# A change to a kernel

A Trainium2 kernel in Tile. Each change is traced through the code before it is run; then its result is given, and at the end why.

## The inputs

From the reference program:

~~~python
D_MODEL = 1024
BATCH = 1
SEQ = 512
DEPTH = 2
N_A = DEPTH // 2
N_B = DEPTH - N_A
PLE_DIM = 256
RWKV_HEAD = 64
RWKV_HEADS = D_MODEL // RWKV_HEAD
DECAY_LORA = 64
ICLR_LORA = 64
GN_EPS = 64e-5
DIFF_HEAD = 64
DIFF_HEADS = D_MODEL // (2 * DIFF_HEAD)
ROPE_DIMS = DIFF_HEAD // 4
ROPE_THETA = 500000.0
Q_BLOCK = 128
NORM_EPS = 1e-6
SUBLN_EPS = 1e-5
kernel_name = 'yoco_rwkv7_diffattn_sandwich_ple'
_drawn_inputs = setup_inputs
def setup_inputs(seed: int = 0) -> dict:
    key = jax.random.key(seed)
    ks = iter(jax.random.split(key, 32))
    D, f32 = D_MODEL, jnp.float32
    nrm = lambda shape, scale: jax.random.normal(next(ks), shape, f32) * scale
    gain = lambda shape: 1.0 + nrm(shape, 0.02)
    return {
        'x': nrm((BATCH, SEQ, D), 1.0),
        'p': nrm((DEPTH, BATCH, SEQ, PLE_DIM), 1.0),
        'norm_pre': gain((DEPTH, D)),
        'norm_post': gain((DEPTH, D)),
        'a_mu': jax.random.uniform(next(ks), (N_A, 6, D), f32),
        'a_w_in': nrm((N_A, 4, D, D), D ** -0.5),
        'a_w0': jax.random.uniform(next(ks), (N_A, D), f32, -6.0, 1.0),
        'a_w1': nrm((N_A, D, DECAY_LORA), D ** -0.5),
        'a_w2': nrm((N_A, DECAY_LORA, D), 0.1),
        'a_a0': nrm((N_A, D), 0.5),
        'a_a1': nrm((N_A, D, ICLR_LORA), D ** -0.5),
        'a_a2': nrm((N_A, ICLR_LORA, D), 0.5 * ICLR_LORA ** -0.5),
        'a_k_k': 1.0 + nrm((N_A, D), 0.1),
        'a_k_a': 1.0 + nrm((N_A, D), 0.1),
        'a_r_k': nrm((N_A, RWKV_HEADS, RWKV_HEAD), 0.1),
        'a_lnx_g': gain((N_A, D)),
        'a_lnx_b': nrm((N_A, D), 0.02),
        'a_w_out': nrm((N_A, D, D), D ** -0.5),
        'kv_norm': gain((D,)),
        'kv_w': nrm((D, 2 * D), D ** -0.5),
        'b_w_in': nrm((N_B, D, 2 * D), D ** -0.5),
        'b_lambda': nrm((N_B, 4, DIFF_HEAD), 0.1),
        'b_subln': gain((N_B, 2 * DIFF_HEAD)),
        'b_w_out': nrm((N_B, D, D), D ** -0.5),
        'ple_w': nrm((DEPTH, PLE_DIM, D), PLE_DIM ** -0.5),
        'ple_gate': nrm((DEPTH, D, D), D ** -0.5),
        'ple_norm': gain((DEPTH, D)),
    }
def setup_inputs(seed=0):
    import zlib
    import numpy as np
    out = dict(_drawn_inputs(seed))
    spreads = {}
    factors = {'norm_post': 3.214,
     'a_lnx_g': 3.786,
     'a_lnx_b': 3.379,
     'kv_norm': 3.918,
     'b_subln': 7.176,
     'ple_norm': 3.329}
    for name, (base, spread) in spreads.items():
        noise = np.random.default_rng([zlib.crc32(name.encode()), seed]).standard_normal(out[name].shape)
        drawn = base * np.exp(spread * noise) if base else spread * noise
        out[name] = jnp.asarray(drawn.astype(out[name].dtype))
    for name, factor in factors.items():
        out[name] = (out[name] * factor).astype(out[name].dtype)
    return out
~~~

## The kernel

This version passes the check below. Parts that the changes do not touch are left out, as marked.

~~~python
import math
from contextlib import ExitStack
import concourse.bass as bass
import concourse.tile as tile
from concourse import mybir
from concourse._compat import with_exitstack
F32 = mybir.dt.float32
F32R = mybir.dt.float32r
AF = mybir.ActivationFunctionType
ALU = mybir.AluOpType
AX = mybir.AxisListType
PSUM = bass.MemoryType.PSUM
P = 128
D = 1024
S = 512
NT = D // P
NB = S // P
CH = 64
NC = S // CH
HN = 64
PLE = 256
DECAY = math.exp(-0.5)
GN_EPS = 64e-5
# ... lines 24 to 28 left out
class Streams:
# ... lines 30 to 34 left out
    def add(self, gen, prio=5, t=0.0):
        x = [gen, t, t, next(gen, None), prio, (None, 0.0)]
        self.st.append(x)
        self.st.sort(key=lambda y: y[4])
        return x
    def settle(self, x):
        fresh = False
        while x[3] is not None and x[3][0] in ("set", "wait", "take", "free", "spawn"):
# ... lines 43 to 63 left out
    def run(self, until=None):
        while True:
            while any([self.settle(x) for x in list(self.st)]):
                pass
            self.st = [x for x in self.st if x[3] is not None]
            if not self.st or (until and all(x[3] is None for x in until)):
                return
            best = None
            for x in self.st:
                if x[3][0] not in ("wait", "take"):
                    eng = x[3][0].rstrip("!")
                    lat = 0.0 if x[5][0] == eng == "PE" else x[5][1]
                    t = max(x[1] + lat, self.clock.get(eng, 0.0))
                    if best is None or t < best[0]:
                        best = (t, x)
            assert best, [(x[0].__name__, x[3]) for x in self.st] + [(k_, len(v)) for k_, v in self.slots.items()]
            t, x = best
            step, weight = x[3]
            eng = step.rstrip("!")
            self.clock[eng] = t + weight
            lat = self.LATENCY.get(eng, 0.15)
            x[2] = max(x[2], t + weight + lat)
            if step == eng:
                x[1], x[5] = t + weight, (eng, lat)
            x[3] = next(x[0], None)
class Core:
    def __init__(self, tc, ctx):
        self.tc, self.nc = tc, tc.nc
        self.uid = 0
        self.const = ctx.enter_context(tc.tile_pool(name="const", bufs=1))
    def name(self, tag):
        self.uid += 1
        return f"{tag}_{self.uid}"
    def tile(self, pool, shape, tag, dt=F32, bufs=None):
        kw = {} if bufs is None else {"bufs": bufs}
        return pool.tile(shape, dt, name=self.name(tag), tag=tag, **kw)
def bc(ap, shape):
    return ap.to_broadcast(shape)
@with_exitstack
def yoco_kernel(ctx: ExitStack, tc: tile.TileContext, I, out, dbg=None):
    nc = tc.nc
    k = Core(tc, ctx)
    cp = k.const
    T = k.tile
# ... lines 108 to 114 stand in the diff
    ring = ctx.enter_context(pool("ring"))
    wlp = ctx.enter_context(pool("wl"))
    hp = ctx.enter_context(pool("hp"))
# ... lines 118 to 125 stand in the diff
        return T(ring, shape, "R", dt, bufs=N_R)
    def RAW(shape):
        return T(wlp, shape, "RAW", F32, bufs=N_RAW)
    def WL(shape, dt=F32R):
        return T(wlp, shape, "WL", dt, bufs=N_W)
    def WH(shape, dt=F32R):
        return T(wlp, shape, "WH", dt, bufs=N_WH)
    def HT(shape, dt=F32):
        return T(hp, shape, "H", dt, bufs=N_H)
    sc = Streams(dict(NBUF, R=N_R, RAW=N_RAW, H=N_H, WL=N_W, WH=N_WH))
    manual = tc.manual_schedule(engines={e.engine for e in (nc.tensor, nc.vector, nc.scalar, nc.gpsimd)})
    manual.__enter__()
    def cload(name, shape, p=cp, eng=None):
        t = T(p, shape, name)
        (eng or nc.sync).dma_start(t, I[name])
        return t
    vec = cload("vec", [P, NVEC, NT], eng=nc.gpsimd)
    ident = cload("ident", [P, P], eng=nc.gpsimd)
# ... lines 144 to 150 left out
    def rsqrt(pl, ssum, scale, eps, n, tag):
        m = T(pl, [P, n], tag + "m", bufs=4)
        r = T(pl, [P, n], tag + "r", bufs=4)
        yield "DVE", 0.1
        nc.vector.tensor_scalar(m, ssum, scale, eps, ALU.mult, ALU.add)
        yield "Pool", 0.35 + 0.15 * n
        nc.gpsimd.tensor_tensor(r, m, half[:, :n], ALU.pow)
        return r
    def mm3(ps, ah, al, bh, bl, first=True, last=True):
        nc.tensor.matmul(ps, ah, bh, start=first, stop=False)
        nc.tensor.matmul(ps, ah, bl, start=False, stop=False)
        nc.tensor.matmul(ps, al, bh, start=False, stop=last)
    W, wants = {}, []
    def want(key, src, shape, hi="R", eng="DVE", scale=None, after=None):
        wants.append((key, src, shape, hi, eng, scale, after))
    def w_load():
        for key, src, shape, _, _, _, after in wants:
            if after is not None:
                yield "wait", after
# ... lines 170 to 175 left out
        for key, _, shape, hp_, eng, scale, _ in wants:
# ... lines 177 to 184 left out
                (nc.vector if eng == "DVE" else nc.gpsimd).tensor_sub(lo, f, hi.bitcast(F32))
# ... lines 186 to 196 left out
    def want_t(key, src, halves, scale=None, after=None):
# ... lines 198 to 200 left out
    def want_f(key, src, eng="DVE"):
        for e in range(NT):
            want((key, e), src[e], [P, NT, P], "WH", eng)
    def dense_t(key, hf, act, evac, order=range(NB), ready=None, prio=1):
        for n, tb in enumerate(order):
# ... lines 206 to 222 left out
    def dense_f(key, act, ready, evac, prio=1):
        for e in range(NT):
            yield "wait", ("W", key, e)
            yield "take", "pd", 1
            wh, wl = W[key, e]
            ps = bank("pd")
            for d in range(NT):
                if e == 0:
                    yield "wait", ready + (d // 2,)
                yield "PE", 0.65
                mm3(ps, wh[:, d, :], wl[:, d, :], *act(d), d == 0, d == NT - 1)
            yield "free", "WL", 1
            yield "free", "WH", 1
            yield "spawn", evac(e, ps), prio
# ... lines 237 to 245 stand in the diff
        yield "DMA", 2.0
        nc.sync.dma_start(xt[tb], I["x"][tb])
        yield "take", "R", 1
        sq = R([P, D])
        ss = T(small, [P, 1], "ss")
        yield "ACT", 0.95
# ... lines 252 to 260 stand in the diff
            yield "take", "pw", 1
            ps = bank("pw")
            if d % 2 == 0:
                yield "take", "R", 2
                xh.append(R([P, 2, S]))
                dx.append(R([P, 2, S]))
            for tb in range(NB):
# ... lines 268 to 277 stand in the diff
        nc.scalar.activation(x_, ps, AF.Copy, scale=vcol(V_G, d))
        yield "free", "pw", 1
        yield "DVE", 0.7
        nc.vector.tensor_sub(y_[:, 1:], x_[:, 0 : S - 1], x_[:, 1:])
# ... lines 282 to 314 stand in the diff
        return h[:, d % 2, :], l[:, d % 2, :]
# ... lines 316 to 324 stand in the diff
        yield "DMA", 1.4
        nc.sync.dma_start(w1, I["w1a1"])
        yield "DVE", 1.1
        nc.vector.tensor_mul(
            m1.rearrange("p d (c e) -> p d c e", c=2),
            w1.rearrange("p d (c e) -> p d c e", c=2),
            bc(vec[:, V_MU + 4 : V_MU + 6, :].rearrange("p c d -> p d c").unsqueeze(3), [P, NT, 2, 64]),
        )
        yield "take", "pS", 1
        ps = bank("pS")
        for d in range(NT):
            yield "wait", ("xh", d)
            yield "PE", 1.71
            nc.tensor.matmul(ps, w1[:, d, :], xh[d // 2][:, d % 2, :], start=(d == 0), stop=False)
            nc.tensor.matmul(ps, m1[:, d, :], dx[d // 2][:, d % 2, :], start=False, stop=(d == NT - 1))
        yield "free", "R", 2
        yield "take", "H", 1
        t = HT([P, S])
        yield "ACT", 0.9
# ... lines 344 to 355 stand in the diff
        nc.sync.dma_start(raw, I["w2a2"])
        yield "ACT", 0.95
        nc.scalar.copy(h, raw)
        yield "Pool", 2.1
        nc.gpsimd.tensor_sub(l, raw, h.bitcast(F32))
        yield "free", "R", 1
        w2.append((h, l))
        yield "set", ("lora",)
    vmean = T(cp, [P, NB, 16], "vmean")
    def v_evac(hf, tb, ps, bank_="pd"):
        tv = ps.rearrange("p (h v) -> p h v", v=HN)
        sm = vmean[:, tb, 8 * hf : 8 * hf + 8]
        yield "DVE", 0.6
        nc.vector.tensor_reduce(sm, tv, AX.X, ALU.add)
# ... lines 370 to 381 left out
    def v_first():
# ... lines 383 to 385 left out
        ps = [bank(t) for t in tags]
        for d in range(NT):
            yield "wait", ("mix", "v", d // 2)
# ... lines 389 to 391 left out
            for tb in range(NB):
                yield "PE", 0.65
                mm3(ps[tb], *v_act(d, tb), wh[:, d % 2, :], wl[:, d % 2, :], d == 0, d == NT - 1)
            if d % 2 == 1:
                yield "free", "WL", 1
                yield "free", "R", 1
        for tb in range(NB):
            yield "spawn", v_evac(0, tb, ps[tb], tags[tb]), 1
# ... lines 400 to 416 stand in the diff
        yield "DVE", 0.4
        nc.vector.tensor_scalar(der[:, 0, :], vec[:, V_W0, :], 0.5, None, ALU.mult)
        nc.vector.tensor_scalar(der[:, 1, :], vec[:, V_A0, :], 0.5, None, ALU.mult)
        nc.vector.tensor_scalar(der[:, 2, :], vec[:, V_KA, :], 0.5, None, ALU.mult)
        nc.vector.tensor_scalar(der[:, 3, :], vec[:, V_KA, :], -0.5, 1.0, ALU.mult, ALU.add)
    def v4(ap):
        return ap.rearrange("p (a b j) -> p a b j", b=2, j=CH)
    def v2(ap):
        return ap.rearrange("p (a b) -> p a b", b=P)
    DA = {}
    def decay(i):
        esl = slice(i * P, (i + 1) * P)
        yield "take", "H", 4
        pf, pi, ta, sq = HT([P, NC, 65]), HT([P, NC, CH]), HT([P, S]), HT([P, S])
        DA[i] = (pf, pi, ta, sq)
        yield "take", "pA", 1
# ... lines 433 to 439 stand in the diff
        nc.scalar.activation(
            pf[:, :, 1:], psw.rearrange("p (c j) -> p c j", j=CH), AF.Tanh, scale=0.5, bias=der[:, 0, i : i + 1]
        )
        yield "free", "pA", 1
# ... lines 444 to 450 stand in the diff
        nc.scalar.activation(ta, psa, AF.Tanh, scale=0.5, bias=der[:, 1, i : i + 1])
        yield "free", "pA", 1
        fl = pf.rearrange("p c j -> p (c j)")
        yield "DVE", 0.65
        nc.vector.tensor_tensor_scan(fl, scanm, fl, 0.0, ALU.mult, ALU.add)
        yield "ACT", 0.5
        nc.scalar.activation(pi, pf[:, :, 1:], AF.Exp, scale=0.5 * DECAY)
        yield "ACT", 0.5
        nc.scalar.activation(pf, pf, AF.Exp, scale=-0.5 * DECAY)
        yield "DVE!", 0.08
        nc.vector.tensor_copy(pcall[:, :, i], pf[:, :, 64])
        yield "set", ("decay", i)
    def decays():
        yield "wait", ("lora",)
        for i in range(NT):
            yield from decay(i)
    def k_evac(i, pk):
# ... lines 468 to 473 left out
        A, B = ar[:, :, 1:3, :], bk[:, :, 1:3, :]
        A2, B2 = (t.rearrange("p a b j -> p a (b j)") for t in (A, B))
        yield "ACT!", 0.48
        nc.scalar.activation(sq, pk, AF.Square, scale=vcol(V_KK, i))
        yield "take", "pS", 1
        pn = bank("pS")
        yield "ACT", 0.48
        nc.scalar.activation(A, v4(pk), AF.Copy, scale=vcol(V_KK, i))
        yield "PE!", 0.3
        for tb in range(NB):
            nc.tensor.matmul(pn[:, 2 * tb : 2 * tb + 2], sq[:, tb * P : (tb + 1) * P], hsel, start=True, stop=True)
        yield "DVE", 0.6
        nc.vector.scalar_tensor_tensor(B2, v2(ta), 1.0, A2, ALU.add, ALU.mult)
        yield "DVE", 0.34
        nc.vector.tensor_scalar(ta, ta, der[:, 2, i : i + 1], der[:, 3, i : i + 1], ALU.mult, ALU.add)
# ... lines 489 to 501 stand in the diff
        yield "ACT!", 0.48
        nc.scalar.activation(cb, bc(c2.unsqueeze(3), [P, NB, 2, HN]), AF.Copy, scale=-1.0)
        piv = pi.rearrange("p (a b) j -> p a b j", b=2)
        pfv = pf.rearrange("p (a b) j -> p a b j", b=2)
        yield "DVE", 0.6
        nc.vector.scalar_tensor_tensor(
            B2, B2, 0.5, pi.rearrange("p (a b) j -> p a (b j)", b=2), ALU.mult, ALU.mult
        )
        yield "take", "pS", 1
        pcb = bank("pS")
        yield "PE!", 0.45
        for tb in range(NB):
            nc.tensor.transpose(pcb[:, tb * P : (tb + 1) * P], cb[:, tb], ident)
        yield "DVE", 0.6
# ... lines 516 to 529 stand in the diff
        nc.gpsimd.tensor_mul(rr, rr, pfv[:, :, :, 1:65])
        yield "free", "pS", 1
        yield "free", "H", 4
        yield "set", ("key", i)
    def k_proj():
        yield from dense_f("k", lambda d: mix_at("k", d), ("mix", "k"), k_evac)
        yield "free", "R", 8
    for tb in range(NB):
        sc.add(x_in(tb), 0)
    sc.add(derive(), 1)
    sc.add(x_norm(), 1)
    sc.add(lora(), 2)
    sc.add(mix(2, "v"), 2)
# ... lines 543 to 655 stand in the diff
        yield "DVE", 1.14
        nc.vector.transpose(nb, bc(na.rearrange("p h t -> p t h").unsqueeze(2), [P, 32, 2, 16]))
        yield "free", "H", 1
        xs, tmp = HT([P, 32, 16]), HT([P, 31, 16])
        yield "Pool!", 1.0
        nc.gpsimd.tensor_copy(xs, eye32)
        for s_ in range(31):
            m, w = 31 - s_, s_ // 2 + 1
            yield "DVE", 0.07 + 0.00105 * m * w
            nc.vector.tensor_mul(
                tmp[:, 0:m, 0:w], bc(xs[:, s_ : s_ + 1, 0:w], [P, m, w]), bc(nb[:, s_ + 1 : 32, s_ : s_ + 1], [P, m, w])
# ... lines 667 to 674 left out
        nc.vector.transpose(xr, bc(xs.unsqueeze(3), [P, 32, 16, 2]))
        yield "free", "H", 1
        yield "take", "H", 2
        x32, xT = HT([P, 16, 32]), HT([P, 16, 32])
        xv = x32.rearrange("p h t -> p t h")
        yield "DVE", 0.4
        nc.vector.tensor_scalar(xv, xr[:, :, 0, :], rowm[:, 0:1], None, ALU.mult)
        yield "DVE", 0.66
        nc.vector.scalar_tensor_tensor(xv, xr[:, :, 1, :], rowm[:, 1:2], xv, ALU.mult, ALU.add)
# ... lines 684 to 782 stand in the diff
            if c_ > 0:
                yield "PE", 0.86
                for ii in range(4):
                    nc.tensor.matmul(
                        pA[:, ii * P : (ii + 1) * P],
                        AR[4 * g + ii][:, cq, 2 * par : 2 * par + 2, :],
                        S_[:, ii, :],
                        start=(ii == 0),
                        stop=False,
                        skip_group_check=True,
                    )
            yield "PE", 0.86
            for n, (ii, hh) in enumerate(heads):
# ... lines 796 to 802 stand in the diff
                )
            yield "take", "H", 1
            gt = HT([P, 512])
            yield "Pool!", 0.5
            nc.gpsimd.memset(gt[Y], 0.0)
            yield "ACT", 0.48
            nc.scalar.copy(gt[U], pA[U])
# ... lines 810 to 820 stand in the diff
                pS = bank("pS")
                yield "PE", 0.86
                for ii in range(4):
# ... lines 824 to 830 stand in the diff
                pv = pS.rearrange("p (a b) -> p a b", b=P)
            yield "PE!", 0.86
            for n, (ii, hh) in enumerate(heads):
# ... lines 834 to 840 stand in the diff
                )
            if c_ < NC - 1:
                for hh in range(2):
                    hs = slice(hh * HN, hh * HN + HN)
                    sv, qv = S_[hs, :, hs], pv[hs, :, hs]
                    if c_ > 0:
                        yield "DVE!", 0.33
                        nc.vector.tensor_add(sv, sv, qv)
                        qv = sv
                    yield "DVE" if hh else "DVE!", 0.33
# ... lines 851 to 867 stand in the diff
            yield "wait", ("gate", 4 * g + e)
        gsl = slice(g * 512, g * 512 + 512)
        yield "take", "R", 1
        f = R([P, 2, S])
        w = f[:, 0]
        gt = f[:, 1].rearrange("p (a b) -> p a b", b=P)
        yield "DMA!", 0.7
        nc.sync.dma_start(w, vcD[cq, :, gsl])
        yield "DMA", 0.7
        nc.sync.dma_start(gt, gD[4 * g : 4 * g + 4, :, cq * P : (cq + 1) * P].rearrange("e p t -> p e t"))
        wg = w.rearrange("p (h v) -> p h v", v=HN)
        bb = bon[:, cq, 4 * g : 4 * g + 4, :].rearrange("p a b -> p (a b)").unsqueeze(2)
        yield "Pool", 1.0
# ... lines 881 to 885 left out
        yield "PE", 0.45
        for x in range(4):
            nc.tensor.transpose(pb_[:, x * P : (x + 1) * P], w[:, x * P : (x + 1) * P], ident)
# ... lines 889 to 894 left out
        yield "free", "pw", 1
        yield "Pool!", 1.0
        nc.gpsimd.tensor_mul(wf, wf, gt)
        yield "ACT", 0.8
# ... lines 899 to 915 stand in the diff
        pt = bank("pw")
# ... lines 917 to 922 stand in the diff
        yield "DVE", 0.6
        nc.vector.tensor_mul(flat(z), pt, f[:, 1])
        yield "free", "pw", 1
# ... lines 926 to 928 left out
        if cq not in zF:
            zF[cq] = None
            yield "take", "R", 2
            zF[cq] = [R([P, NT, P], F32R) for _ in range(2)]
            yield "set", ("zF", cq)
        yield "wait", ("zF", cq)
        hi, lo = (t[:, 4 * g : 4 * g + 4] for t in zF[cq])
        yield "ACT", 0.48
        nc.scalar.copy(hi, z)
# ... lines 938 to 965 stand in the diff
        for hf in range(2):
            want(("plw", l, hf), I["ple_w"][l, hf], ROW)
    want_ple(0)
    want_t("plg0", I["ple_gate0"], (0, 1))
    LAYER1 = [("kv", 0), ("kv", 2), ("b", 0), ("b", 2), ("kv", 1), ("kv", 3), ("b", 1), ("b", 3)]
    for key, hf in LAYER1:
        want_t(key, I["kv_w" if key == "kv" else "b_w_in"], (hf,), V_GKV if key == "kv" else V_G1)
    want_ple(1)
    want_t("out1", I["b_w_out"], (0, 1))
    want_t("plg1", I["ple_gate1"], (0, 1))
    sums = {(l, n): T(cp, [P, NB, 2], f"ss{l}{n}") for l in range(2) for n in ("y", "z")}
    gains, hs, hF, pe = {}, {}, {}, {}
# ... lines 978 to 998 left out
    def to_f(src):
        yield "take", "R", 2
        hi, lo = R([P, NT, P], F32R), R([P, NT, P], F32R)
        for g in range(2):
            yield "take", "pw", 1
            pt = bank("pw")
# ... lines 1005 to 1108 left out
    def f_act(parts, key=()):
# ... lines 1110 to 1124 left out
    def rope_evac(dst, key):
        def f(hf, tb, ps):
# ... lines 1127 to 1143 left out
            pt = bank("pw")
# ... lines 1145 to 1166 left out
        nc.scalar.activation(t, ps, AF.Tanh, scale=0.5)
# ... lines 1168 to 1173 left out
        for n, (key, hf) in enumerate(LAYER1):
# ... lines 1175 to 1203 left out
    def heads_(par):
        yield "wait", ("lam",)
        for hg, qb in units:
# ... lines 1207 to 1218 left out
            for x in (par, par + 2):
# ... lines 1220 to 1257 left out
                pt = bank("pw")
# ... lines 1259 to 1278 left out
    def unit_end(hg, qb):
# ... lines 1280 to 1304 left out
        pt = bank("pw")
# ... lines 1306 to 1315 left out
        yield "set", ("oF", hg, qb)
    def attn_done():
        for hg in range(2):
            for qb in range(NB):
                yield "wait", ("oF", hg, qb)
            yield "free", "R", 8
    def trunk():
        yield from layer_end(0, f_act(zF), z_ready, I["x"], 8)
        yield from layer1_proj()
        yield from layer_end(
            1, lambda d, tb: tuple(oF[d // 4, tb][:, n, d % 4, :] for n in range(2)),
            lambda tb: [("oF", hg, tb) for hg in range(2)], hD, 8,
        )
# ... lines 1329 to 1335 stand in the diff
    sind = cload("sind", [P, NB, 8], lp)
    cmask = cload("cmask", [P, S], lp)
    lq, lpq, le = T(lp, [P, 4, HN], "lq"), T(lp, [P, 2, HN], "lpq"), T(lp, [P, 2], "le")
    nlam, subl = T(lp, [P, 1], "nlam"), T(lp, [P, 1], "subl")
    sc.add(lam_(), 3)
    for par in range(2):
        sc.add(heads_(par), 4)
    sc.add(attn_done(), 0)
    def late():
        yield "wait", ("dense", "b", 3)
        yield "spawn", gain("post1"), 5
        yield "spawn", ple(1), 10
    sc.add(late(), 0)
# ... lines 1349 to 1351 left out
def _consts():
# ... lines 1353 to 1363 left out
    sc = np.ones((NC, 65), f)
# ... lines 1365 to 1369 left out
    hs = np.zeros((P, 2), f)
# ... lines 1371 to 1424 left out
def kernel(**inputs):
# ... lines 1426 to 1431 left out
    I = {
# ... lines 1433 to 1440 left out
~~~

## The check

Each version is built for the chip and then run in the instruction-level simulator with its race detector on. The run must end, and the outputs must be finite and agree with the reference within bounds. A version can fail by a data race, a semaphore race, a deadlock, NaN or inf, wrong values, a read of memory that it has not written, or a refusal by the build. The simulator fills memory that was never written with NaN and refuses most reads of bytes that still belong to an earlier tile. Tile gives a tile its slot at its first write; tiles of one tag take their slots in the order in which the code first writes them, while other ready work may be reordered; a deadlock over slots is found when the kernel is built.

## Change 1, to the kernel above

~~~diff
--- before.py
+++ after.py
@@ -108,7 +108,7 @@
     def pool(name, bufs=1, **kw):
         return tc.tile_pool(name=name, bufs=bufs, **kw)
     dram = ctx.enter_context(pool("dram", space=bass.MemoryType.DRAM))
-    N_R, N_RAW, N_W, N_WH, N_H = 33, 3, 5, 3, 8
+    N_R, N_RAW, N_W, N_WH, N_H = 30, 3, 5, 3, 11
     gD = dram.tile([NT, P, S], F32, name="gD")
     vcD = dram.tile([NB, P, D], F32, name="vcD")
     hD = dram.tile([NB, P, D], F32, name="hD")
@@ -118,8 +118,8 @@
     small = ctx.enter_context(pool("small", 4))
     pp = ctx.enter_context(pool("psum", space=PSUM))
     NBUF = {"pd": 2, "pw": 2, "pA": 2, "pS": 2}
-    pac = pool("pa", side="right")
-    pa = pac.__enter__()
+    axc = pool("ax", side="right")
+    ax = axc.__enter__()
     def bank(tag):
         return T(pp, [P, 512], tag, bufs=NBUF[tag])
     def R(shape, dt=F32):
@@ -237,9 +237,9 @@
         yield "set", ("dense", key)
     want_t("v", I["w_v"], (0, 1))
     want_f("r", I["w_r"], "Pool")
+    want_f("g", I["w_g"], "Pool")
     want_f("k", I["w_k"], "Pool")
-    want_f("g", I["w_g"])
-    xt, xh, dx, dg = [None] * NB, [], [], [None] * NB
+    xt, xh, dx, dg = [None] * NB, [], [], []
     def x_in(tb):
         yield "take", "R", 1
         xt[tb] = R([P, D])
@@ -252,9 +252,13 @@
         nc.scalar.activation(sq, xt[tb], AF.Square, accum_out=ss)
         yield "free", "R", 1
         r = yield from rsqrt(small, ss, 1.0 / D, EPS, 1, "rs")
-        dg[tb] = T(pa, [P, P], f"dg{tb}")
+        if tb == 0:
+            yield "take", "R", 1
+            dg.append(R([P, NB, P]))
+            yield "set", ("diag",)
+        yield "wait", ("diag",)
         yield "DVE", 0.15
-        nc.vector.tensor_scalar(dg[tb], ident, r, None, ALU.mult)
+        nc.vector.tensor_scalar(dg[0][:, tb], ident, r, None, ALU.mult)
         yield "set", ("dg", tb)
     def x_norm():
         for d in range(NT):
@@ -268,10 +272,10 @@
                 yield "wait", ("dg", tb)
                 yield "PE", 0.3
                 nc.tensor.matmul(
-                    ps[:, tb * P : (tb + 1) * P], xt[tb][:, d * P : (d + 1) * P], dg[tb], start=True, stop=True
+                    ps[:, tb * P : (tb + 1) * P], xt[tb][:, d * P : (d + 1) * P], dg[0][:, tb], start=True, stop=True
                 )
             yield "spawn", x_evac(d, ps), 0
-        yield "free", "R", 4
+        yield "free", "R", 5
     def x_evac(d, ps):
         x_, y_ = xh[d // 2][:, d % 2, :], dx[d // 2][:, d % 2, :]
         yield "ACT", 0.57
@@ -282,33 +286,30 @@
         nc.vector.tensor_scalar(y_[:, 0:1], x_[:, 0:1], -1.0, None, ALU.mult)
         yield "set", ("xh", d)
     mixes = {}
-    def mix(c, key, do_split=True, after=None):
+    def mix(c, key, after=None):
         mixes[key] = []
         for j in range(4):
             yield "wait", ("xh", 2 * j)
             yield "wait", ("xh", 2 * j + 1)
             if after is not None:
                 yield "wait", after
-            yield "take", "R", 1 + do_split
-            l = R([P, 2, S], F32R if do_split else F32)
-            h = R([P, 2, S], F32R) if do_split else None
+            yield "take", "R", 2
+            h, l = R([P, 2, S], F32R), R([P, 2, S], F32R)
             for u in range(2):
-                if do_split:
-                    yield "take", "H", 1
-                m = HT([P, S]) if do_split else l[:, u, :]
+                yield "take", "H", 1
+                m = HT([P, S])
                 yield "DVE", 0.6
                 nc.vector.scalar_tensor_tensor(
                     m, dx[j][:, u, :], vcol(V_MU + c, 2 * j + u), xh[j][:, u, :], ALU.mult, ALU.add
                 )
-                if do_split:
-                    yield "ACT", 0.48
-                    nc.scalar.copy(h[:, u, :], m)
-                    yield "DVE!", 0.6
-                    nc.vector.tensor_sub(l[:, u, :], m, h[:, u, :].bitcast(F32))
-                    yield "free", "H", 1
+                yield "ACT", 0.48
+                nc.scalar.copy(h[:, u, :], m)
+                yield "DVE!", 0.6
+                nc.vector.tensor_sub(l[:, u, :], m, h[:, u, :].bitcast(F32))
+                yield "free", "H", 1
             mixes[key].append((h, l))
             yield "set", ("mix", key, j)
-            if key == "g":
+            if key == "k":
                 yield "free", "R", 2
     def mix_at(key, d):
         h, l = mixes[key][d // 2]
@@ -316,9 +317,7 @@
     def then_free(gen, n):
         yield from gen
         yield "free", "R", n
-    lrh = T(pa, [P, S], "lrh", F32R)
-    lrl = T(pa, [P, S], "lrl", F32R)
-    w2 = []
+    w2, lr = [], []
     def lora():
         yield "take", "R", 2
         w1, m1 = R([P, NT, P]), R([P, NT, P])
@@ -344,12 +343,15 @@
         nc.scalar.activation(t[0:64], ps[0:64], AF.Tanh)
         nc.scalar.copy(t[64:P], ps[64:P])
         yield "free", "pS", 1
+        yield "take", "R", 1
+        lr_ = R([P, 2, S], F32R)
+        lr.extend((lr_[:, 0], lr_[:, 1]))
         yield "ACT", 0.48
-        nc.scalar.copy(lrh, t)
-        yield "DVE", 0.6
-        nc.vector.tensor_sub(lrl, t, lrh.bitcast(F32))
+        nc.scalar.copy(lr[0], t)
+        yield "DVE", 0.6
+        nc.vector.tensor_sub(lr[1], t, lr[0].bitcast(F32))
         yield "free", "H", 1
-        yield "wait", ("dense", "v", 1)
+        yield "wait", ("dense", "r")
         yield "take", "R", 3
         raw, l, h = R([P, D]), R([P, D], F32R), R([P, D], F32R)
         yield "DMA", 1.4
@@ -400,17 +402,34 @@
         yield from dense_t("v", 1, v_act, v_evac)
         yield "free", "R", 8
     AR, BK = [], []
+    def r_proj():
+        yield "wait", ("mix", "r", 3)
+        yield "take", "R", 8
+        yield "set", ("room",)
+        yield from dense_f("r", lambda d: mix_at("r", d), ("mix", "r"), r_evac)
+        yield "free", "R", 8
     def r_evac(e, ps):
-        yield "take", "R", 1
         ar = R([P, NB, 4, CH])
         AR.append(ar)
         yield "ACT", 0.5
         nc.scalar.copy(ar[:, :, 0:4:3, :], ps.rearrange("p (a b j) -> p a b j", b=2, j=CH))
         yield "free", "pd", 1
-    scanm = cload("scanm", [P, NC * 65], pa, nc.gpsimd)
-    hsel = cload("hsel", [P, 2], pa, nc.gpsimd)
-    rksel = cload("rksel", [P, NT, 2], pa, nc.gpsimd)
-    der = T(pa, [P, 4, NT], "der")
+    def g_evac(e, ps):
+        yield "take", "H", 1
+        th = HT([P, S])
+        yield "ACT", 0.52
+        nc.scalar.activation(th, ps, AF.Tanh, scale=0.5)
+        yield "DVE", 0.6
+        nc.vector.scalar_tensor_tensor(th, th, 1.0, ps, ALU.add, ALU.mult)
+        yield "free", "pd", 1
+        yield "DMA", 0.7
+        nc.sync.dma_start(gD[e], th)
+        yield "free", "H", 1
+        yield "set", ("gate", e)
+    scanm = cload("scanm", [P, NC * 65], ax, nc.gpsimd)
+    hsel = cload("hsel", [P, 2], ax, nc.gpsimd)
+    rksel = cload("rksel", [P, NT, 2], ax, nc.gpsimd)
+    der = T(ax, [P, 4, NT], "der")
     pcall = T(cp, [P, NC, NT], "pcall")
     bon = T(cp, [P, NB, NT, 2], "bon")
     def derive():
@@ -433,7 +452,7 @@
         psw = bank("pA")
         yield "PE", 0.65
         w2h, w2l = w2[0]
-        mm3(psw, w2h[0:64, esl], w2l[0:64, esl], lrh[0:64], lrl[0:64])
+        mm3(psw, w2h[0:64, esl], w2l[0:64, esl], lr[0][0:64], lr[1][0:64])
         yield "Pool!", 0.2
         nc.gpsimd.memset(pf[:, :, 0:1], 0.0)
         yield "ACT!", 0.5
@@ -444,7 +463,7 @@
         yield "take", "pA", 1
         psa = bank("pA")
         yield "PE", 0.65
-        mm3(psa, w2h[64:P, esl], w2l[64:P, esl], lrh[64:P], lrl[64:P])
+        mm3(psa, w2h[64:P, esl], w2l[64:P, esl], lr[0][64:P], lr[1][64:P])
         yield "DVE!", 0.4
         nc.vector.tensor_scalar(pf[:, :, 1:], pf[:, :, 1:], 1.0, None, ALU.add)
         yield "ACT", 0.48
@@ -489,13 +508,13 @@
         yield "DVE", 0.6
         nc.vector.tensor_mul(ta, ta, pk)
         yield "free", "pd", 1
-        c2 = T(pa, [P, NB, 2], "c2", bufs=2)
+        c2 = T(ax, [P, NB, 2], "c2", bufs=2)
         yield "DVE", 0.1
         nc.vector.tensor_scalar(c2, pn[:, 0 : 2 * NB].rearrange("p (a b) -> p a b", b=2), 1e-24, None, ALU.max)
         yield "DVE", 0.1
         nc.vector.reciprocal(c2, c2)
         yield "free", "pS", 1
-        cb = T(pa, [P, NB, 2, HN], "cb", bufs=2)
+        cb = T(ax, [P, NB, 2, HN], "cb", bufs=2)
         rr = ar[:, :, 0:4:3, :]
         yield "Pool!", 1.2
         nc.gpsimd.tensor_mul(v4(sq), rr, v4(ta))
@@ -516,14 +535,14 @@
         nc.vector.tensor_mul(bk[:, :, 0:4:3, :], v4(ta), piv)
         yield "DVE", 0.6
         nc.vector.tensor_mul(A, A, pfv[:, :, :, 0:64])
+        yield "DVE", 0.6
+        nc.vector.tensor_mul(A2, A2, v2(pcb))
+        yield "free", "pS", 1
         yield "take", "pS", 1
         pb = bank("pS")
-        yield "PE!", 0.3
+        yield "PE", 0.3
         for tb in range(NB):
             nc.tensor.matmul(pb[:, 2 * tb : 2 * tb + 2], sq[:, tb * P : (tb + 1) * P], rksel[:, i, :], start=True, stop=True)
-        yield "DVE", 0.6
-        nc.vector.tensor_mul(A2, A2, v2(pcb))
-        yield "free", "pS", 1
         yield "ACT!", 0.1
         nc.scalar.copy(bon[:, :, i, :], pb[:, 0 : 2 * NB].rearrange("p (a b) -> p a b", b=2))
         yield "Pool", 1.2
@@ -543,113 +562,117 @@
     sc.add(v_first(), 4)
     sc.add(w_load(), 3)
     sc.add(w_split(), 3)
-    sc.add(mix(0, "r", True, ("mix", "v", 3)), 5)
-    sc.add(then_free(dense_f("r", lambda d: mix_at("r", d), ("mix", "r"), r_evac), 8), 5)
-    sc.add(mix(1, "k", True, ("mix", "r", 3)), 6)
-    sc.add(mix(3, "g", False, ("mix", "k", 3)), 6)
-    sc.add(decays(), 3)
-    sc.add(k_proj(), 6)
+    sc.add(mix(0, "r", ("mix", "v", 3)), 5)
+    sc.add(r_proj(), 5)
+    sc.add(mix(3, "g", ("room",)), 6)
+    sc.add(then_free(dense_f("g", lambda d: mix_at("g", d), ("mix", "g"), g_evac), 8), 6)
+    sc.add(mix(1, "k", ("mix", "g", 3)), 7)
+    sc.add(decays(), 5)
+    sc.add(k_proj(), 7)
     def keys_done():
         for i in range(NT):
             yield "wait", ("key", i)
-        yield "free", "R", 2
+        yield "free", "R", 3
         yield "set", ("keys",)
-    def g_split():
-        for j in range(4):
-            yield "wait", ("mix", "g", j)
-            yield "take", "R", 2
-            h, l, m = R([P, 2, S], F32R), R([P, 2, S], F32R), mixes["g"][j][1]
-            yield "ACT", 0.95
-            nc.scalar.copy(h, m)
-            yield "DVE", 1.14
-            nc.vector.tensor_sub(l, m, h.bitcast(F32))
-            yield "free", "R", 1
-            mixes["g"][j] = (h, l)
-            yield "set", ("gsplit", j)
-    def g_evac(e, ps):
-        yield "take", "H", 1
-        th = HT([P, S])
-        yield "ACT", 0.52
-        nc.scalar.activation(th, ps, AF.Tanh, scale=0.5)
-        yield "DVE", 0.6
-        nc.vector.scalar_tensor_tensor(th, th, 1.0, ps, ALU.add, ALU.mult)
-        yield "free", "pd", 1
-        yield "DMA", 0.7
-        nc.sync.dma_start(gD[e], th)
-        yield "free", "H", 1
-        yield "set", ("gate", e)
-    sc.add(g_split(), 7)
-    sc.add(then_free(dense_f("g", lambda d: mix_at("g", d), ("gsplit",), g_evac, 2), 8), 8)
-    sc.run([sc.add(keys_done(), 0)])
-    pac.__exit__(None, None, None)
-    qc = pool("q", side="right")
-    qp = qc.__enter__()
-    cmk = cload("cmk", [P, 2, P], qp)
-    eye32 = cload("eye32", [P, 32, 16], qp)
-    rowm = cload("rowm", [P, 4], qp)
-    bdc, bdw = T(qp, [P, 16, HN], "bdc"), T(qp, [P, 16, HN], "bdw")
+    sc.add(keys_done(), 0)
+    cmk = cload("cmk", [P, 2, P], ax, nc.gpsimd)
+    eye32 = cload("eye32", [P, 32, 16], ax, nc.gpsimd)
+    rowm = cload("rowm", [P, 4], ax, nc.gpsimd)
+    bdc, bdw = T(ax, [P, 16, HN], "bdc"), T(ax, [P, 16, HN], "bdw")
     HALF = {0: (slice(64, P), slice(0, 64)), 1: (slice(0, 64), slice(64, P))}
     AOFF, ROFF = (64, 0), (0, 64)
-    G, NA, X, UV, YT = {}, {}, {}, {}, {}
+    G, N, X, UV, YT = {}, {}, {}, {}, {}
     heads = [(ii, hh) for ii in range(4) for hh in range(2)]
     quads = [slice(32 * q, 32 * q + 32) for q in range(4)]
-    def gram(cq):
-        for g in range(2):
-            yield "take", "R", 2
+    batches = [(0, 0), (0, 1), (1, 0), (1, 1)]
+    def keys_of(g):
+        for i in range(4 * g, 4 * g + 4):
+            yield "wait", ("key", i)
+    def lower(g, cp):
+        yield from keys_of(g)
+        yield "take", "R", 1
+        n_ = N[g, cp] = R([P, 16, HN])
+        for u in range(2):
+            cq = 2 * cp + u
+            yield "take", "pw", 1
+            ps = bank("pw")
+            yield "PE", 1.9
+            for ii in range(4):
+                for par in range(2):
+                    for hh in range(2):
+                        x = (4 * hh + ii) * HN
+                        hs = slice(hh * 64, hh * 64 + 64)
+                        i = 4 * g + ii
+                        nc.tensor.matmul(
+                            ps[HALF[par][0], x : x + HN], BK[i][hs, cq, 1 + par, :], AR[i][hs, cq, 1 + par, :],
+                            start=True, stop=True,
+                        )
+            yield "DVE", 0.6
+            nc.vector.tensor_mul(
+                n_[:, 8 * u : 8 * u + 8, :],
+                ps.rearrange("p (a b) -> p a b", b=HN),
+                bc(cmk[:, 0, HN:].unsqueeze(1), [P, 8, HN]),
+            )
+            yield "free", "pw", 1
+        yield "set", ("N", g, cp)
+    def lowers(g):
+        for cp in range(2):
+            yield from lower(g, cp)
+    def gram(cq, g):
+        if cq >= 2:
+            yield "wait", ("rec", 2 * cq - 3, g)
+        yield "take", "R", 2
+        for hh in range(2):
+            G[cq, hh, g] = R([P, 4, 2, P])
+        for p2 in range(2):
+            pool_ = "pw" if (cq, g) == (0, 0) else "pd"
+            yield "take", pool_, 2
+            pg = [bank(pool_) for _ in range(2)]
+            yield "PE", 2.0
+            for ii in range(2):
+                i = 4 * g + 2 * p2 + ii
+                for par in range(2):
+                    x = (2 * ii + par) * P
+                    for hh in range(2):
+                        hs = slice(hh * 64, hh * 64 + 64)
+                        nc.tensor.matmul(
+                            pg[hh][:, x : x + P],
+                            BK[i][hs, cq, 2 * par : 2 * par + 2, :],
+                            AR[i][hs, cq, 2 * par : 2 * par + 2, :],
+                            start=True,
+                            stop=True,
+                        )
             for hh in range(2):
-                G[cq, hh, g] = R([P, 4, 2, P])
-            for p2 in range(2):
-                pool_ = ("pS", "pw", "pd", "pd")[cq]
-                yield "take", pool_, 2
-                pg = [bank(pool_) for _ in range(2)]
-                yield "PE", 2.0
-                for ii in range(2):
-                    i = 4 * g + 2 * p2 + ii
-                    for par in range(2):
-                        x = (2 * ii + par) * P
-                        for hh in range(2):
-                            hs = slice(hh * 64, hh * 64 + 64)
-                            nc.tensor.matmul(
-                                pg[hh][:, x : x + P],
-                                BK[i][hs, cq, 2 * par : 2 * par + 2, :],
-                                AR[i][hs, cq, 2 * par : 2 * par + 2, :],
-                                start=True,
-                                stop=True,
-                            )
-                for hh in range(2):
-                    yield "DVE", 0.6
-                    nc.vector.tensor_mul(
-                        G[cq, hh, g][:, 2 * p2 : 2 * p2 + 2].rearrange("p a b c -> p a (b c)"),
-                        pg[hh].rearrange("p (a b) -> p a b", b=2 * P),
-                        bc(cmk.rearrange("p a b -> p (a b)").unsqueeze(1), [P, 2, 2 * P]),
-                    )
-                    yield "free", pool_, 1
-        yield "take", "H", 1
-        na = NA[cq] = HT([P, 16, 32])
-        for g in range(2):
-            for hh in range(2):
-                yield "ACT", 0.8
-                for qd in range(4):
-                    r = quads[qd]
-                    par = 1 - qd // 2
-                    o = AOFF[par] + 32 * (qd % 2)
-                    nc.scalar.copy(na[r, 8 * hh + 4 * g : 8 * hh + 4 * g + 4, :], G[cq, hh, g][r, :, par, o : o + 32])
-        yield "set", ("gram", cq)
-    def grams():
+                yield "DVE", 0.6
+                nc.vector.tensor_mul(
+                    G[cq, hh, g][:, 2 * p2 : 2 * p2 + 2].rearrange("p a b c -> p a (b c)"),
+                    pg[hh].rearrange("p (a b) -> p a b", b=2 * P),
+                    bc(cmk.rearrange("p a b -> p (a b)").unsqueeze(1), [P, 2, 2 * P]),
+                )
+                yield "free", pool_, 1
+        yield "set", ("gram", cq, g)
+    def grams(g):
+        yield from keys_of(g)
         for cq in range(NB):
-            yield from gram(cq)
-    def inverse(cq):
-        if cq == 0:
+            yield from gram(cq, g)
+    def inverse(n):
+        g, cp = batches[n]
+        yield "wait", ("N", g, cp)
+        if n == 0:
             yield "Pool!", 2.0
             nc.gpsimd.memset(bdc, 0.0)
             nc.gpsimd.memset(bdw, 0.0)
-        if cq < 2:
-            yield "take", "RAW", 1
-            X[cq] = RAW([P, 16, HN])
-            yield "Pool!", 1.0
-            nc.gpsimd.memset(X[cq], 0.0)
-        yield "wait", ("gram", cq)
-        na = NA[cq]
+        xpool = "RAW" if g == 0 else "R"
+        yield "take", xpool, 1
+        Xc = X[g, cp] = (RAW if g == 0 else R)([P, 16, HN])
+        yield "Pool!", 1.0
+        nc.gpsimd.memset(Xc, 0.0)
+        n_ = N[g, cp]
+        yield "take", "H", 1
+        na = HT([P, 16, 32])
+        for q, r in enumerate(quads):
+            yield "ACT", 0.6
+            nc.scalar.copy(na[r], n_[r, :, 32 * (q % 2) : 32 * (q % 2) + 32])
         yield "take", "H", 2
         yield "take", "WH", 1
         nb = WH([P, 32, 32], F32)
@@ -684,99 +707,92 @@
         yield "free", "WH", 1
         fl = lambda t: t.rearrange("p a j -> p (a j)")
         pv_ = lambda ps, j: ps.rearrange("p (a j) -> p a j", j=j)
-        Xc = X[cq % 2]
         yield "DVE", 0.6
         nc.vector.transpose(fl(xT), fl(x32))
-        if cq > 0:
-            yield "wait", ("prep", cq - 1)
-        yield "ACT!", 1.6
-        for hh, g in ((0, 0), (0, 1), (1, 0), (1, 1)):
-            for par in range(2):
-                q = quads[2 - 2 * par]
-                o = AOFF[par] + 32
-                c0 = 32 * (1 - par)
-                nc.scalar.copy(
-                    bdc[q, 8 * hh + 4 * g : 8 * hh + 4 * g + 4, c0 : c0 + 32], G[cq, hh, g][q, :, par, o : o + 32]
-                )
+        if n > 0:
+            yield "wait", ("prep",) + batches[n - 1]
+        yield "ACT!", 1.2
+        for par in range(2):
+            q = quads[2 - 2 * par]
+            c0 = 32 * (1 - par)
+            nc.scalar.copy(bdc[q, :, c0 : c0 + 32], n_[q, :, 32:64])
         yield "take", "pw", 1
         ps = bank("pw")
         yield "PE", 3.4
         for hd in range(16):
             nc.tensor.matmul(ps[0:64, 32 * hd : 32 * hd + 32], bdc[:, hd, :], xT[:, hd, :], start=True, stop=True)
         yield "ACT", 1.0
-        for n in range(2):
-            nc.scalar.copy(bdw[quads[2 * n + 1], :, quads[n]], pv_(ps, 32)[quads[n]])
+        for j in range(2):
+            nc.scalar.copy(bdw[quads[2 * j + 1], :, quads[j]], pv_(ps, 32)[quads[j]])
         yield "free", "pw", 1
-        if cq >= 2:
-            for g in range(2):
-                yield "wait", ("rec", 2 * cq - 3, g)
+        yield "free", "R", 1
         yield "ACT!", 1.95
-        for n, q in enumerate(quads):
-            nc.scalar.copy(Xc[q, :, 32 * (n % 2) : 32 * (n % 2) + 32], x32[q])
+        for j, q in enumerate(quads):
+            nc.scalar.copy(Xc[q, :, 32 * (j % 2) : 32 * (j % 2) + 32], x32[q])
         yield "take", "pw", 1
         ps = bank("pw")
         yield "PE", 3.4
         for hd in range(16):
             nc.tensor.matmul(ps[0:64, 32 * hd : 32 * hd + 32], bdw[:, hd, :], x32[:, hd, :], start=True, stop=True)
         yield "ACT", 1.0
-        for n in range(2):
-            nc.scalar.copy(Xc[quads[2 * n], :, 32:64], pv_(ps, 32)[quads[n]])
+        for j in range(2):
+            nc.scalar.copy(Xc[quads[2 * j], :, 32:64], pv_(ps, 32)[quads[j]])
         yield "free", "pw", 1
         yield "free", "H", 2
-        yield "set", ("prep", cq)
+        yield "set", ("prep", g, cp)
     def bkt(i, cq, par):
         return BK[i][:, cq, 2 * par : 2 * par + 2, :].rearrange("p a j -> p (a j)")
-    def operands():
+    def operands(g):
+        gsl = slice(g * 512, g * 512 + 512)
+        for cp in range(2):
+            yield "wait", ("N", g, cp)
         for c_ in range(NC):
             cq, par = c_ // 2, c_ % 2
-            yield "wait", ("gram", cq)
+            yield "wait", ("gram", cq, g)
             if c_ > 1:
-                for g in range(2):
-                    yield "wait", ("rec", c_ - 2, g)
+                yield "wait", ("rec", c_ - 2, g)
             U, Y = HALF[par]
-            yield "take", "WL", 1
-            t = UV[c_] = WL([P, D], F32)
-            yield "DMA!", 0.7
-            nc.sync.dma_start(t[Y], vcD[cq, Y])
-            yield "Pool!", 0.9
+            if par == 0:
+                yield "take", "WL", 1
+                UV[cq, g] = WL([P, 2, S], F32)
+                yield "set", ("uv", cq, g)
+            t = UV[cq, g][:, par]
+            yield "DMA!", 0.5
+            nc.sync.dma_start(t[Y], vcD[cq, Y, gsl])
+            yield "Pool!", 0.5
             nc.gpsimd.memset(t[U], 0.0)
-            for g in range(2):
-                yield "take", "pw", 1
-                pt = bank("pw")
-                yield "PE", 0.45
-                for ii in range(4):
-                    nc.tensor.transpose(pt[:, ii * P : (ii + 1) * P], bkt(4 * g + ii, cq, par), ident)
-                yield "ACT", 0.8
-                for ii in range(4):
-                    nc.scalar.copy(bkt(4 * g + ii, cq, par), pt[:, ii * P : (ii + 1) * P])
-                yield "free", "pw", 1
-            yield "set", ("opnd", c_)
+            yield "take", "pw", 1
+            pt = bank("pw")
+            yield "PE", 0.55
+            for ii in range(4):
+                nc.tensor.transpose(pt[:, ii * P : (ii + 1) * P], bkt(4 * g + ii, cq, par), ident)
+            yield "ACT", 0.7
+            for ii in range(4):
+                nc.scalar.copy(bkt(4 * g + ii, cq, par), pt[:, ii * P : (ii + 1) * P])
+            yield "free", "pw", 1
+            yield "set", ("opnd", c_, g)
     S_all = []
-    uv_use = {}
     def recur(g):
         if g == 0:
             yield "take", "WH", 1
             S_all.append(WH([P, 2, 4, P], F32))
-        yield "wait", ("opnd", 0)
+            yield "set", ("state",)
+        yield "wait", ("state",)
         S_ = S_all[0][:, g]
         yield "Pool", 0.5
         nc.gpsimd.memset(S_, 0.0)
-        gsl = slice(g * 512, g * 512 + 512)
         def cols(ii, hh, off=0):
             a = off + ii * P + hh * HN
             return slice(a, a + HN)
         for c_ in range(NC):
             cq, par = c_ // 2, c_ % 2
+            if c_ % 4 == 0:
+                yield "wait", ("prep", g, cq // 2)
+            yield "wait", ("opnd", c_, g)
             if par == 0:
-                yield "wait", ("prep", cq)
-            yield "wait", ("opnd", c_)
-            if cq not in YT:
-                YT[cq] = None
-                yield "take", "R", 1
-                YT[cq] = R([P, D])
-                yield "set", ("yt", cq)
-            yield "wait", ("yt", cq)
-            yT, uv = YT[cq], UV[c_]
+                yield "take", "H", 1
+                YT[cq, g] = HT([P, S])
+            yT, uv = YT[cq, g], UV[cq, g][:, par]
             U, Y = HALF[par]
             yield "take", "pA", 1
             pA = bank("pA")
@@ -796,7 +812,7 @@
                 nc.tensor.matmul(
                     pA[U, cols(ii, hh)],
                     G[cq, hh, g][:, ii, par, AOFF[par] : AOFF[par] + HN],
-                    uv[:, cols(ii, hh, g * 512)],
+                    uv[:, cols(ii, hh)],
                     start=(c_ == 0 and n == 0),
                     stop=True,
                     skip_group_check=True,
@@ -810,11 +826,11 @@
             yield "PE", 0.86
             for ii, hh in heads:
                 nc.tensor.matmul(
-                    pA[U, cols(ii, hh)], X[cq % 2][:, 8 * hh + 4 * g + ii, :], gt[:, cols(ii, hh)],
+                    pA[U, cols(ii, hh)], X[g, cq // 2][:, 8 * (cq % 2) + 4 * hh + ii, :], gt[:, cols(ii, hh)],
                     start=True, stop=True, skip_group_check=True,
                 )
             yield "ACT", 0.48
-            nc.scalar.copy(uv[U, gsl], pA[U])
+            nc.scalar.copy(uv[U], pA[U])
             yield "free", "H", 1
             if c_ < NC - 1:
                 yield "take", "pS", 1
@@ -824,7 +840,7 @@
                     nc.tensor.matmul(
                         pS[:, ii * P : (ii + 1) * P],
                         bkt(4 * g + ii, cq, par),
-                        uv[:, g * 512 + ii * P : g * 512 + (ii + 1) * P],
+                        uv[:, ii * P : (ii + 1) * P],
                         start=True,
                         stop=True,
                     )
@@ -834,7 +850,7 @@
                 nc.tensor.matmul(
                     pA[Y, cols(ii, hh)],
                     G[cq, hh, g][:, ii, par, ROFF[par] : ROFF[par] + HN],
-                    uv[:, cols(ii, hh, g * 512)],
+                    uv[:, cols(ii, hh)],
                     start=(c_ == 0 and n == 0),
                     stop=True,
                     skip_group_check=True,
@@ -851,17 +867,15 @@
                     nc.vector.tensor_mul(sv, qv, bc(pcall[hs, c_, 4 * g : 4 * g + 4].unsqueeze(2), [HN, 4, HN]))
                 yield "free", "pS", 1
             yield "ACT!", 0.48
-            nc.scalar.copy(yT[Y, gsl], pA[Y])
+            nc.scalar.copy(yT[Y], pA[Y])
             yield "free", "pA", 1
-            uv_use[c_] = uv_use.get(c_, 0) + 1
-            if uv_use[c_] == 2:
+            if par == 1:
                 yield "free", "WL", 1
-            if par == 1:
                 yield "free", "R", 2
-                if cq >= 2 and g == 1:
-                    yield "free", "RAW", 1
+            if c_ % 4 == 3:
+                yield "free", "RAW" if g == 0 else "R", 1
             yield "set", ("rec", c_, g)
-    fin, zF = {}, {}
+    zF = {}
     def finish(cq, g):
         yield "wait", ("rec", 2 * cq, g)
         for e in range(4):
@@ -899,17 +913,17 @@
         for x in range(4):
             nc.scalar.activation(gt[:, x], gt[:, x], AF.Copy, scale=vcol(V_LG, 4 * g + x))
         yield "wait", ("rec", 2 * cq + 1, g)
-        y = YT[cq][:, gsl]
+        y = YT[cq, g]
         yg = y.rearrange("p (h v) -> p h v", v=HN)
         yield "take", "H", 1
         sq = HT([P, 8, HN])
         yield "ACT", 0.52
         nc.scalar.activation(sq, yg, AF.Square)
-        s2 = T(qp, [P, 8], "gvar", bufs=4)
+        s2 = T(ax, [P, 8], "gvar", bufs=4)
         yield "DVE", 0.6
         nc.vector.tensor_reduce(s2, sq, AX.X, ALU.add)
         yield "free", "H", 1
-        rs = yield from rsqrt(qp, s2, 1.0 / HN, GN_EPS, 8, "grs")
+        rs = yield from rsqrt(ax, s2, 1.0 / HN, GN_EPS, 8, "grs")
         yield "DVE", 0.6
         nc.vector.tensor_mul(yg, yg, bc(rs.unsqueeze(2), [P, 8, HN]))
         yield "take", "pw", 1
@@ -917,6 +931,7 @@
         yield "PE", 0.45
         for x in range(4):
             nc.tensor.transpose(pt[:, x * P : (x + 1) * P], y[:, x * P : (x + 1) * P], ident)
+        yield "free", "H", 1
         yield "take", "H", 1
         z = HT([P, 4, P])
         flat = lambda t: t.rearrange("p a b -> p (a b)")
@@ -938,28 +953,26 @@
         yield "DVE", 0.6
         nc.vector.tensor_sub(lo, z, hi.bitcast(F32))
         yield "free", "H", 1
-        fin[cq] = fin.get(cq, 0) + 1
-        if fin[cq] == 2:
-            yield "free", "R", 1
         yield "set", ("z", cq, g)
     def mix_done():
         for g in range(2):
             yield "wait", ("rec", NC - 1, g)
-        yield "free", "R", 2 * NT
+            yield "free", "R", NT
         yield "free", "WH", 1
         for cq in range(NB):
             for g in range(2):
                 yield "wait", ("z", cq, g)
-    for cq in range(NB):
-        for g in range(2):
-            sc.add(finish(cq, g), 2)
-        sc.add(inverse(cq), 2)
     for g in range(2):
-        sc.add(recur(g), 1)
-    sc.add(operands(), 2)
-    sc.add(grams(), 4)
+        for cq in range(NB):
+            sc.add(finish(cq, g), 3)
+        sc.add(recur(g), 2)
+        sc.add(operands(g), 3)
+        sc.add(grams(g), 4)
+        sc.add(lowers(g), 3)
+    for n in range(4):
+        sc.add(inverse(n), 3)
     ROW = [P, 2, S]
-    last_uv = ("yt", NB - 1)
+    last_uv = ("uv", NB - 1, 1)
     want_t("out0", I["a_w_out"], (0, 1), after=last_uv)
     def want_ple(l):
         want(("pT", l), I["pT"][l], ROW)
@@ -1329,7 +1342,7 @@
     sc.add(gain("post0"), 3)
     sc.add(trunk(), 9)
     sc.run([sc.add(mix_done(), 0)])
-    qc.__exit__(None, None, None)
+    axc.__exit__(None, None, None)
     lpc = pool("lp", side="right")
     lp = lpc.__enter__()
     cosd = cload("cosd", [P, NB, 16], lp)
~~~

### Trace

1. The hunks in order.
- Ring counts: "R" 33 to 30, "H" 8 to 11; the left-out shapes decide the space.
- Pool `pa` becomes `ax`, open until `mix_done`.
- Weight order r, g, k; `dg` becomes one R tile [P, NB, P]; `x_norm` frees 5.
- `mix` always splits; key "k" frees xh/dx.
- `lrh`, `lrl` move into one R tile; w2 waits on `("dense", "r")`.
- `r_proj` takes 8 R ahead; `g_evac` moves up.
- `k_evac`: `pcb` is read and freed before `pb` is taken ("pS").
- The first `sc.run` goes, so both phases share one schedule.
- New `lower` ("pw" bank, tile N); `gram` per (cq, g) on "pw"/"pd".
- `inverse` per batch (g, cp); `operands(g)`; UV [P, 2, S] in "WL"; YT in "H".
- `recur`, `finish`, `mix_done`: indices and frees follow.

2. `dg`: stream tb = 0 takes the tile and sets `("diag",)`; the others wait. Each writes `dg[0][:, tb]` before `("dg", tb)`, which `x_norm` awaits. Frees: 4 xt plus 1 dg give 5. Consistent.

3. `lora`: takes 2, frees 2, takes 1 (`lr_`), takes 3, frees 1; 3 stay held, and `keys_done` frees 3. `lr[0]` and `lr[1]` are written by the copy and the subtraction before `("lora",)`. `("dense", "r")` is set by the closing line of `dense_f`, `yield "set", ("dense", key)`.

4. R budget of 30. After `x_norm`: xh/dx 8, `lr_` 1, mix v 8, mix r 8, total 25. `r_proj` asks for 8 more, 33 > 30, so it stalls until the v path frees its 8 (17, then 25). The printed v path does not wait on r. After `("room",)`, mix g takes 2 twice (29) and stalls. r weights come before g weights, so `dense_f("r")` ends and frees 8 (21); mix g ends (25); w2 peaks at 28, holds 27; mix k j = 0 takes 2 (29) and frees 2 per trip. `dense_f("g")` frees 8 (19). The BK takes in `k_evac` are in left-out lines. Printed counts show no cycle here.

5. `k_evac`: `tensor_mul(A2, A2, v2(pcb))` now precedes the free and the take of `pb`, so one "pS" slot is held at a time; no value changes.

6. `lower`, indices. cq = 2cp + u; x = (4hh + ii)·64 runs 0, 64, 128, 192 for hh = 0 and 256 to 448 for hh = 1; the last ends at column 512, one bank. Output partitions: par = 0 gives 64 to 127, par = 1 gives 0 to 63. All 128 × 512 elements are written before the `tensor_mul`, each by one `start=True, stop=True` matmul, so cleared bits lose no sum. `n_` slot 8u + 4hh + ii matches `8 * (cq % 2) + 4 * hh + ii` in `recur`. Index 1 + par picks from `ar[:, :, 1:3, :]` and `bk[:, :, 1:3, :]`, the A and B parts, matching AOFF = (64, 0). `keys_of(g)` puts the writes of AR and BK first. The mask `cmk[:, 0, HN:]` agrees with the old use on partitions 64 to 127; its contents on 0 to 63 come from `_consts`, left out.

7. `lower`, PE tiles. `hs = slice(hh * 64, hh * 64 + 64)`: both operands start at partition 0 for hh = 0 and at 64 for hh = 1, K = 64. The Trainium skill, "TensorE: Matmul & The Clock Gate", states that the row tile follows the operands' start partition, and that matmuls in distinct row groups run concurrently although they start and end in order. By hand, ii = 0, par = 0:
- hh = 0: row tile 0, `ps[64:128, 0:64]`.
- hh = 1, the next PE instruction: row tile 64, `ps[64:128, 256:320]`.
Then par = 1: `ps[0:64, 0:64]` from row tile 0, `ps[0:64, 256:320]` from row tile 64. The last pair, ii = 3, writes columns 192:256 and 448:512 of partitions 0 to 63.

8. Do the two writes of a pair share bank and quadrants? `ps = bank("pw")` is one [P, 512] fp32 tile, 2048 bytes per partition, one bank. Both write the same two quadrants. The Trainium skill, "PSUM — Partial Sum Buffer", states that different row tiles may not access one bank at once, that software must synchronise them, and that two such TensorE writes into one bank × quadrant raise the collision error. Is there a wait between them? The 16 matmuls follow a single `yield "PE", 1.9`, nothing lies between them, and Tile gives two TensorE instructions queue order only, which does not cover row tiles. Disjoint columns do not help, since the unit is bank × quadrant. `gram` has the same `hs` split and sends it to `pg[hh]`, one bank per row tile; `lower` drops that separation. This is an unordered pair of PSUM writes, 8 pairs per u trip, 8 trips in all, on every schedule.

9. `gram`: takes 2 banks of "pw" or "pd", each with 2 slots, and frees one per hh. `("rec", 2*cq-3, g)` for cq = 2 is chunk 1, whose par = 1 branch frees the 2 R of G[0]. `operands(g)` overwrites `bkt` only after both `("N", g, cp)` and `("gram", cq, g)`, so `lower` and `gram` read BK untransposed.

10. `inverse`: `na[r]` takes columns 0:32 or 32:64 of `n_` by quadrant, the diagonal blocks; `bdc` takes columns 32:64 on quads 2 and 0. `Xc` is zeroed, then filled; `bdc`/`bdw` reuse is chained by `("prep",) + batches[n - 1]`. N is freed once per batch after its last read. X is freed at c_ = 3 and 7, "RAW" for g = 0 and "R" for g = 1, matching the takes. Whether X holding 2 of 3 RAW slots beside `w_load` can stall depends on left-out lines.

11. `operands`/`recur`: UV[cq, g][:, par] gets its Y half by DMA and its U half by memset before `("opnd", c_, g)`; one WL take at par = 0, one free at par = 1. YT[cq, g] gets partitions 0 to 63 at par = 0 and 64 to 127 at par = 1; `finish` reads after `("rec", 2*cq+1, g)` and frees H after the transposes. `S_` is zeroed after `("state",)`. `mix_done` frees 8 R per g, 16 in all, as before. No wait on v's completion is printed for the `vcD` read, but the keys need w2, which needs `("dense", "r")`, which needs the v frees of step 4.

12. Weighing. The row-tile pair in `lower` is certain from printed lines and is met as soon as keys 0 to 3 are done. Space with `ax` open longer, slot stalls with fewer R, and the mask contents are possible faults that rest on left-out lines and rank below it. The forecast is a PSUM bank conflict between the hh = 0 and hh = 1 matmuls writing `ps` in `lower`, reported as a data race.

Verdict before the run: it fails with a data race (chance of passing: 17 in 100).

### Result

The version failed with a data race.

~~~text
PsumBankConflict: PSUM bank conflict (core 0): PE WRITE(pw_335_1674) and the earlier PE WRITE(pw_335_1674) both use PSUM bank 0, partitions 64-95, and nothing orders them: the earlier instruction is PE instruction #844 and engine PE is only synchronized with PE instructions through #807. PSUM collision: two Tensor Engine matmuls from different row tiles (stationary operands at SBUF partitions 0 and 64, tiling mode 64x64) write the same PSUM bank quadrant (partitions 64-127 and 64-127) without ordering. The PE array runs different row tiles of one tiling mode concurrently; on trn2 this is NRT error 1004 (PSUM_COLLISION) at 4 or more fp32 columns per matmul and silently wrong sums at 1-2 columns.
Prior Instruction I-1693 :  PE Matmult out=[dt.float32@pw_335_1674_set+32768:[[512, 64], [1, 64]]] in=[dt.float32@R_153_684_set+64:[[1024, 64], [1, 64]], dt.float32@R_274_1342_set+64:[[1024, 64], [1, 64]]] start_tensor_calc=True stop_tensor_calc=True tile_size=(64, 64) tile_position=(0, 64) 
Current Instruction I-1694 :  PE Matmult out=[dt.float32@pw_335_1674_set+33024:[[512, 64], [1, 64]]] in=[dt.float32@R_153_684_set+65600:[[1024, 64], [1, 64]], dt.float32@R_274_1342_set+65600:[[1024, 64], [1, 64]]] start_tensor_calc=True stop_tensor_calc=True tile_size=(64, 64) tile_position=(64, 64) 
~~~

## Trying a fix

Steps 7 and 8 found it: I-1693 is the hh = 0 matmul and I-1694 the hh = 1 matmul of `lower`, at offsets 32768 and 33024 of pw_335_1674, from row tiles 0 and 64. Each row tile needs its own bank, as `gram` gives with `pg[hh]`.

~~~diff
--- before.py
+++ after.py
@@ -595,24 +595,26 @@
         for u in range(2):
             cq = 2 * cp + u
-            yield "take", "pw", 1
-            ps = bank("pw")
+            yield "take", "pw", 2
+            ps = [bank("pw") for _ in range(2)]
             yield "PE", 1.9
             for ii in range(4):
                 for par in range(2):
                     for hh in range(2):
-                        x = (4 * hh + ii) * HN
+                        x = ii * HN
                         hs = slice(hh * 64, hh * 64 + 64)
                         i = 4 * g + ii
                         nc.tensor.matmul(
-                            ps[HALF[par][0], x : x + HN], BK[i][hs, cq, 1 + par, :], AR[i][hs, cq, 1 + par, :],
+                            ps[hh][HALF[par][0], x : x + HN], BK[i][hs, cq, 1 + par, :], AR[i][hs, cq, 1 + par, :],
                             start=True, stop=True,
                         )
-            yield "DVE", 0.6
-            nc.vector.tensor_mul(
-                n_[:, 8 * u : 8 * u + 8, :],
-                ps.rearrange("p (a b) -> p a b", b=HN),
-                bc(cmk[:, 0, HN:].unsqueeze(1), [P, 8, HN]),
-            )
-            yield "free", "pw", 1
+            for hh in range(2):
+                o = 8 * u + 4 * hh
+                yield "DVE", 0.34
+                nc.vector.tensor_mul(
+                    n_[:, o : o + 4, :],
+                    ps[hh][:, 0 : 4 * HN].rearrange("p (a b) -> p a b", b=HN),
+                    bc(cmk[:, 0, HN:].unsqueeze(1), [P, 4, HN]),
+                )
+                yield "free", "pw", 1
         yield "set", ("N", g, cp)
     def lowers(g):
~~~

Each bank now receives one row tile, and its columns 0 to 255 are all written before the multiply reads them. N keeps its order, 8u + 4hh + ii. Both "pw" slots are taken in one step, as `gram` does for (0, 0), and the printed holders free theirs without needing a second. The altered schedule could stall, and wrong values or another race may have been hidden by the first error; these weigh less than the cure. Chance of passing: 80 in 100.

The patched version passed the check.

The run confirms that one bank per row tile removes the conflict, and that no stall or wrong value lay behind it in the simulator; the patched version was not run on a chip. The patch cures the fault and keeps the matmuls of the two row tiles unordered against each other. It gives up a "pw" slot: each u trip takes both and fills half of each bank. One pair per batch, shared by both u trips, would also keep each row tile in its own bank.

## Why change 1 failed

The deciding rule comes from the Trainium skill, "PSUM — Partial Sum Buffer": different row tiles may not access one bank at once, and software must order them. Before the change `gram` kept to it with `pg[hh]`, one bank per row tile. On a chip (not run), page and message both give error 1004 from 4 fp32 columns up; these matmuls write 64.

The trace in hindsight. Steps 7 and 8 decided it, and they hold: they named partitions 64 to 127 with columns 0:64 and 256:320, the pair reported.

Steps 4, 6 (mask contents) and 10 (RAW slots) rested in part on left-out lines and said so. Step 4's total of 25 leaves out the R slots of v's weights, which `v_first` frees one at a time; its finding that `r_proj` waits for the v frees stands. Step 11 found no printed wait for the `vcD` read and argued the order from a chain through w2 and the v frees.

The patched version differs only in `lower`, so it keeps the ring counts 30 and 11, the long-lived `ax`, the mask `cmk[:, 0, HN:]` and the `vcD` read. Its pass settles, for the check, the doubts about space, slot stalls, the mask and the `vcD` read.

To carry over. Where matmuls of one tiling mode take their operands from different row tiles (K of 64 or less, at different start partitions) and nothing orders them, check that each row tile writes its own PSUM tile, since disjoint columns of one bank and quadrant still collide.
